# A change to a kernel

A Trainium2 kernel in raw Bass. Each change is traced through the code before it is run; then its result is given, and at the end why.

## The inputs

From the reference program:

~~~python
D_MODEL = 1024
BATCH = 1
SEQ = 256
DEPTH = 2
FOX_HEADS = 8
FOX_HEAD_DIM = 64
FOX_WIDTH = FOX_HEADS * FOX_HEAD_DIM
MLA_HEADS = 8
MLA_NOPE_DIM = 64
MLA_ROPE_DIM = 32
MLA_V_DIM = 64
MLA_WIDTH = MLA_HEADS * MLA_V_DIM
D_MIX = FOX_WIDTH + MLA_WIDTH
Q_LORA_RANK = 256
KV_LORA_RANK = 128
ROPE_THETA = 10000.0
IN_WIDTH = 3 * FOX_WIDTH + FOX_HEADS + Q_LORA_RANK + KV_LORA_RANK + MLA_ROPE_DIM
Q_BLOCK = 128
N_GROUPS = 8
EXPERTS_PER_GROUP = 4
N_EXPERTS = N_GROUPS * EXPERTS_PER_GROUP
TOP_K_IN_GROUP = 2
D_EXPERT = 256
EXPERT_BLOCK = 128
NORM_EPS = 1e-6
MIX_WIDTH = D_MODEL // 2
RET_HEAD_DIM = 128
RET_HEADS = MIX_WIDTH // RET_HEAD_DIM
RET_CHUNK = 128
ROPE_BASE = 10000.0
RWKV_HEAD_DIM = 64
RWKV_HEADS = MIX_WIDTH // RWKV_HEAD_DIM
DECAY_LORA = 64
AAA_LORA = 64
GATE_LORA = 128
CONV_WIDTH = 3
N_BRANCHES = 3
RET_COLS = 4 * MIX_WIDTH
RWKV_COLS = 3 * MIX_WIDTH + DECAY_LORA + AAA_LORA + GATE_LORA
CONV_COLS = 3 * MIX_WIDTH
N_GROUPS_2 = 4
TOP_K = 2
def setup_inputs(seed=0):
    out = dict(first_inputs(seed))
    for name, value in second_inputs(seed + 1).items():
        if name != "x":
            out[name + "_2"] = value
    return out
def setup_inputs(seed=0):
    import zlib
    import numpy as np
    out = dict(_drawn_inputs(seed))
    spreads = {}
    factors = {'q_norm': 2.889,
     'norm1_g_2': 3.206,
     'norm2_g_2': 3.994,
     'final_norm_g_2': 8.601,
     'b_ada_2': 2.672,
     'b_gate_2': 8.0,
     'ret_gn_g_2': 8.0,
     'rwkv_k_k_2': 17.804,
     'rwkv_gn_g_2': 29.979,
     'b_router_group_2': 22.755,
     'b_router_expert_2': 7.081}
    for name, (base, spread) in spreads.items():
        noise = np.random.default_rng([zlib.crc32(name.encode()), seed]).standard_normal(out[name].shape)
        drawn = base * np.exp(spread * noise) if base else spread * noise
        out[name] = __import__('jax').numpy.asarray(drawn.astype(out[name].dtype))
    for name, factor in factors.items():
        out[name] = (out[name] * factor).astype(out[name].dtype)
    return out
~~~

## The kernel

This version passes the check below. Parts that the changes do not touch are left out, as marked.

~~~python
from contextlib import ExitStack
import numpy as np
import concourse.bass as bass
from concourse import mybir
F32 = mybir.dt.float32
I32 = mybir.dt.int32
ALU = mybir.AluOpType
ACT = mybir.ActivationFunctionType
AX = mybir.AxisListType.X
P = 128
L = 2
T = 256
TT = T // P
D = 1024
KT = D // P
HEADS = 8
HD = 64
NOPE, ROPE = 64, 32
QKD = NOPE + ROPE
QR, KVR = 256, 128
REST = HEADS + QR + KVR + ROPE
NE = 32
NG1, NG2 = 8, 4
F1, F2 = 256, 512
MW = 512
MT = MW // P
RH = 4
CH = 32
NCH = P // CH
EPS, HEPS, REPS = 1e-6, 1e-5, 64e-5
# ... lines 31 to 33 left out
UQ_N, UKV_N = HEADS * QKD, HEADS * 2 * HD
CONST = {}
def constants():
    p = np.arange(P)
    cols = []
    def put(name, a):
        a = np.asarray(a, np.float32).reshape(P, -1)
        at = sum(c.shape[1] for c in cols)
# ... lines 42 to 54 left out
    lg = np.log1p(-np.exp2(-5.0 - np.arange(RH, dtype=np.float32))).astype(np.float32)
    rel = (p[None, :] - p[:, None]).astype(np.float32)
    scale = np.float32(P ** -0.5)
# ... lines 58 to 60 left out
    at = (p % HD)[:, None]
# ... lines 62 to 85 left out
R1_N, R2_N = NG1 + NE, NG2 + NE
SMALL1 = 2 * UQ_N + UKV_N + KT * R1_N
SMALL2 = 2 * MW + KT * R2_N
RET, RWKV, LORA, CONV, MERGE, OUT2, MOE2 = 0, 4, 7, 8, 11, 20, 22
EXTRA1, EXTRA2 = 3, 4
ADA_CHUNKS, ADA_P1, ADA_HEADS = 12, 4, 2
MOE1 = 6
def build(nc, dram, out):
    ctx = ExitStack()
    with ctx:
        def sb(name, shape, dt=F32):
            return ctx.enter_context(nc.sbuf_tensor(name, shape, dt))
        owners, layer_sems = [ctx], []
        def sem(name):
            s = owners[-1].enter_context(nc.semaphore(name))
            layer_sems.append(s)
            return s
# ... lines 103 to 110 left out
        hT = sb("hT", [P, KT, T])
        xnT = sb("xnT", [P, KT, T])
        cst = sb("cst", [P, CONST_TABLE.shape[1]])
        vec = sb("vec", [P, max(N1, N2)])
        vecg = sb("vecg", [P, NV])
        row = sb("row", [1, 64])
        small = sb("small", [P, SMALL1])
        rope_tab = sb("rope_tab", [P, 2, TT, ROPE // 2])
        ret_tab = sb("ret_tab", [P, 2, TT, P // 2])
        arena = sb("arena", [P, 22016])
        mod = sb("mod", [P, 6 * KT])
        mod_sums = sb("mod_sums", [P, L, 6 * KT])
        gains = sb("gains", [P, 2, KT])
# ... lines 124 to 129 stand in the diff
            a, b = CONST[name]
            return cst[0:n, a:b]
        def V1(name):
            a, b = VEC1[name]
            return vec[:, a:b]
# ... lines 135 to 140 left out
        def ar(at, *shape, n=P):
            size = int(np.prod(shape))
            v = arena[0:n, at:at + size]
            if len(shape) == 2:
                v = v.rearrange("p (a b) -> p a b", a=shape[0])
            if len(shape) == 3:
                v = v.rearrange("p (a b c) -> p a b c", a=shape[0], b=shape[1])
            return v
# ... lines 149 to 157 left out
        def load(sp, n, src, width=SLOT):
# ... lines 159 to 161 left out
        def load_early(sp, n, at, src, width=SLOT):
# ... lines 163 to 187 left out
        def ada_dots(dve, sems, l, ch, i, places, c, js=range(4)):
# ... lines 189 to 197 left out
        def setup():
            in_loaded, x_loaded, c_loaded = sem("in_loaded"), sem("x_loaded"), sem("c_loaded")
            sums = norm_sems("n1a0")
            s_dve = sem("setup_dve")
# ... lines 202 to 265 left out
        sq, rstd = ar(11000, KT, T), ar(11000 + KT * T, T)
        def norm_sems(tag):
            return tuple(sem(f"{tag}_{n}") for n in ("added", "sq", "sum", "root"))
        def norm_squares(act, sems, b, known=False):
            added, sq_ready, sum_ready, root_ready = sems
            nc.scalar.preload_act_table(ACT.Sqrt)
            for q in range(4):
                if not known:
                    act.wait_ge(added, 2 * q + 2)
                nc.scalar.activation(sq[:, 2 * q:2 * q + 2, :], hT[:, 2 * q:2 * q + 2, :], ACT.Square).then_inc(sq_ready, 1)
            act.wait_ge(sum_ready, 1)
            nc.scalar.activation(rstd, b[:, 0:T], ACT.Sqrt, scale=1.0 / D, bias=EPS).then_inc(root_ready, 1)
        def norm_sums(pe, sems, b, ks=range(KT)):
            added, sq_ready, sum_ready, root_ready = sems
            for k in ks:
                pe.wait_ge(sq_ready, k // 2 + 1)
                last = nc.tensor.matmul(b[:, 0:T], K("ones"), sq[:, k, :], start=k == 0, stop=k == KT - 1)
                if k == KT - 1:
                    last.then_inc(sum_ready, 1)
        def norm_rstd(dve, sems):
            added, sq_ready, sum_ready, root_ready = sems
            dve.wait_ge(root_ready, 1)
            nc.vector.reciprocal(rstd, rstd)
        def norm_scale(dve, scaled, gain, dest):
            for k in range(KT):
                last = nc.vector.scalar_tensor_tensor(dest[:, k, :], hT[:, k, :], gain[:, k:k + 1], rstd, ALU.mult, ALU.mult)
                if scaled is not None:
                    last.then_inc(scaled, 1)
        def norm_shift(act, scaled, shifted, shift):
# ... lines 295 to 300 stand in the diff
        latn = ar(3920, TT, QR + KVR)
        cqT, ckvT = ar(4688, 2, T), ar(5200, T)
# ... lines 303 to 310 left out
        wr1 = small[:, 2 * UQ_N + UKV_N:SMALL1].rearrange("p (k n) -> p k n", k=KT)
        def moe1_chunk(l, n):
            return dram["w_exp1"][l, n - MOE1]
        def project1(l, ada):
            scaled = sem("n1a_scaled")
# ... lines 316 to 347 left out
                                    nc.tensor.matmul(o[:, 0:HEADS], K("ones", 1), row[0:1, 0:HEADS], start=False, stop=False)
# ... lines 349 to 371 left out
        def latents():
            sq_ready, ms_ready, root_ready, lat_ready, turned, lat_T, q_ready, kv_ready, kv_ready2, q_in_sbuf, forget_e, forget_l = (
                sem(f"lat_{n}") for n in ("sq", "ms", "root", "lat", "turned", "T", "q", "kv", "kv2", "qsb", "fe", "fl"))
            s_dve = sem("lat_dve")
# ... lines 376 to 459 left out
                                last = nc.tensor.transpose(bank[b][0:QKD, T * i + P * t:T * i + P * t + P], src[:, t, 2 * (b % 4) + i, :], K("ident"))
# ... lines 461 to 471 left out
        def attention():
# ... lines 473 to 493 left out
            with nc.Block() as block:
# ... lines 495 to 531 left out
                                last = nc.tensor.transpose(bank[2 + n % 2][:, P * k:P * k + P], zb[n % 6][:, P * k:P * k + P], K("ident"))
# ... lines 533 to 560 left out
                    nc.gpsimd.tensor_tensor(pick, K("ones").unsqueeze(1).broadcast_to([P, HEADS // 2, P]), K("pair").unsqueeze(2).broadcast_to([P, HEADS // 2, P]),
                                            ALU.mult).then_inc(pick_ready, 1)
# ... lines 563 to 603 left out
                def _(act):
# ... lines 605 to 609 left out
                    def to_sbuf(n):
# ... lines 611 to 613 left out
                        nc.scalar.copy(pT[n % 4], bank[2 + n % 2][:, 0:COLS]).then_inc(pT_ready, 1)
                    nc.scalar.preload_act_table(ACT.Exp)
                    for n in range(NH + 3):
                        if n < NH:
                            exps(n)
                        if n == 1:
                            act.wait_ge(decay_made, 1)
# ... lines 621 to 639 stand in the diff
                def _(act):
                    nc.scalar.preload_act_table_set("natural_log_exp_and_others")
                    for b in range(4):
                        act.wait_ge(sums_ready, b + 1)
# ... lines 644 to 650 stand in the diff
                        pe.wait_ge(sq_ready, b + 1)
                        nc.tensor.matmul(bank[b][:, :], K("blk64"), heads[:, 2 * b:2 * b + 2, :], start=True, stop=True).then_inc(sums_ready, 1)
                    for n in range(4, 6):
                        arrived(pe, n)
                        w = chunk(n, KT, MW)
                        for j in range(4):
                            if n == 5 and j == 3:
                                pe.wait_ge(norms[0], 1)
                            for k in range(KT):
                                if n == 4 and j == 0:
                                    pe.wait_ge(mix_ready, k + 1)
# ... lines 662 to 671 stand in the diff
                        dve.wait_ge(rstd_ready, j // 2 + 1)
                        nc.vector.scalar_tensor_tensor(mixT[:, j, :], mixT[:, j, :], gain[:, j:j + 1], heads[:, j, :], ALU.mult,
                                                       ALU.mult).then_inc(mix_ready, 1)
                    for n in range(4, 6):
                        for i in range(4):
                            j = 4 * (n - 4) + i
                            if j in (1, 3):
                                a = j // 2
                                ada_dots(dve, ada, 0, L * ADA_P1 + ADA_HEADS * l + a, ADA_P1 + a, places, c_all)
                            if i < 3:
                                dve.wait_ge(proj_ready, 3 * (n - 4) + i + 1)
# ... lines 683 to 689 stand in the diff
        rT, kT, vT = (ar(4096 + 1024 * i, MT, T) for i in range(3))
        lowT = ar(7168, 2, T)
        convT = small[:, SMALL2:SMALL2 + 1024].rearrange("p (j t) -> p j t", j=MT)
        y_ret, y_rwkv, y_conv = (ar(10752 + 1024 * i, MT, T) for i in range(3))
        lora_wa, lora_g = small[:, 0:MW], small[:, MW:2 * MW]
        wr2 = small[:, 2 * MW:2 * MW + KT * R2_N].rearrange("p (k n) -> p k n", k=KT)
# ... lines 696 to 708 left out
        def head_norm(tag, y, sq, sums, n, eps, gain, finish):
            mean_ready, flat, sq_ready, var_ready, log_ready, rstd_ready = (sem(f"{tag}_{x}") for x in ("mean", "flat", "sq", "var", "log", "rstd"))
            s_dve = sem(f"{tag}_dve")
# ... lines 712 to 751 left out
        def project2(l):
            half_made, taken, mixed_in, scaled, shifted, s_dve = (sem(f"p2_{n}") for n in ("half", "taken", "mixed", "scaled", "shifted", "dve"))
            rot_ready, turned, tr_ready, s_made, st_ready, o_made, o_taken = (sem(f"ret_{n}") for n in ("rot", "turned", "tr", "s", "st", "o", "taken"))
            mean_made, flat_ready, sq_ready, var_made, log_ready, rstd_ready = (sem(f"nret_{n}") for n in ("mean", "flat", "sq", "var", "log", "rstd"))
            low_shifted, low_ready, lora_made, w_ready, a_ready, g_ready, kk_ready, kk_sq, ss_made, ms_ready, kk_log, kn_ready = (
                sem(f"wkv_{n}") for n in ("lowsh", "low", "lora", "w", "a", "g", "kk", "kksq", "ss", "ms", "kklog", "kn"))
            ex_in, cum_ready, rk_ready, rk_made, bonus_ready, q_ready, ends_in, tok_turned = (
                sem(f"wkv_{n}") for n in ("exin", "cum", "rk", "rksum", "bonus", "q", "endsin", "turned"))
            mu, cw = V2("rwkv_mu_2"), V2("conv_w_2")
            gain = V2("ret_gn_g_2")
# ... lines 762 to 768 left out
            sumT, sq = y_rwkv, ar(16896, MT, T)
# ... lines 770 to 827 left out
                                last = nc.tensor.transpose(bank[4 + i][:, P * h:P * h + P], x[:, P * h:P * h + P], K("ident"))
# ... lines 829 to 833 left out
                            last = nc.tensor.transpose(bank[4][:, P * h:P * h + P], qd[:, h, :], K("ident"))
# ... lines 835 to 857 left out
                            nc.tensor.matmul(bank[6 + i][:, :], K("ones"), y_ret[:, 2 * i:2 * i + 2, :], start=True, stop=True).then_inc(mean_made, 1)
# ... lines 859 to 861 left out
                            nc.tensor.matmul(bank[4 + i][:, :], K("ones"), nsq[:, 2 * i:2 * i + 2, :], start=True, stop=True).then_inc(var_made, 1)
# ... lines 863 to 885 left out
                                last = nc.tensor.transpose(bank[4 + b][:, P * j:P * j + P], x, K("ident"))
# ... lines 887 to 1090 left out
        def rwkv_solve():
# ... lines 1092 to 1096 left out
                sem(f"chn_{n}") for n in ("turned", "tokact", "tokdve", "gsin", "gtmade", "gs", "next", "state", "rs", "yset", "ymade"))
# ... lines 1098 to 1118 left out
            with nc.Block() as block:
# ... lines 1120 to 1160 left out
                                last = nc.tensor.transpose(bank[(3, 7)[t]][:, P * j:P * j + P], x[:, j, P * t:P * t + P], K("ident"))
# ... lines 1162 to 1194 left out
                                last = nc.tensor.transpose(bank[4 * t + w][:, P * j:P * j + P], fin[t][:, j, P * w:P * w + P], K("ident"))
# ... lines 1196 to 1313 left out
                def _(dve):
# ... lines 1315 to 1372 left out
                    def next_state(n):
                        at = 256 * (n // NCH)
                        dve.wait_ge(next_made, n + 1)
                        nc.vector.tensor_copy(S[n + 1], bank[(2, 3, 6, 7)[n % NCH]][:, at:at + 256].rearrange("p (q m) -> p q m", q=4)).then_inc(state_ready, 1)
                    next_state(0)
                    for t in range(TT):
                        dve.wait_ge(fin_turned, t + 1)
                        rs = qrT[:, :, t, 1, :]
                        nc.vector.tensor_tensor(rs, rs, wide(bank[4 * t][:, :], MT), ALU.add).then_inc(rs_ready, 1)
                    for n in range(1, NN - 1):
                        next_state(n)
                        if n == NCH:
# ... lines 1385 to 1387 left out
                            nc.vector.tensor_tensor(y, y, wide(bank[0][:, :], MT)[:, :, CH:P], ALU.add)
                    dve.wait_ge(y_set, 2)
                    dve.wait_ge(y_made, 2)
# ... lines 1391 to 1396 stand in the diff
            ada, c_in, c_ready = ada_sems(), sem("mrg_c"), sem("mrg_cready")
            ahead = l + 1 < L
            places, c_raw, c_now = (512, 4608), ar(8704, D), ar(9728, D)
            sg = ar(13824, 4, T)
            tmp = ar(0, 2, T)
            with nc.Block() as block:
                @block.sync
                def _(sp):
                    if ahead:
                        sp.dma_start(c_raw, dram["c_row"]).then_inc(c_in, 16)
# ... lines 1407 to 1435 left out
                def _(act):
# ... lines 1437 to 1439 left out
                    for i in range(3):
                        for d in range(KT):
# ... lines 1442 to 1448 left out
                            nc.scalar.activation(sg[:, m % 4, :], bank[m % 8][:, 0:T], ACT.Sigmoid, bias=V2("b_gate_2")[:, m:m + 1]).then_inc(gate_ready, 1)
                @block.vector
                def _(dve):
# ... lines 1452 to 1455 left out
                    for m in range(3 * KT):
# ... lines 1457 to 1462 left out
                            nc.vector.tensor_tensor(merged[:, d, :], sg[:, m % 4, :], bank[m % 8][:, T:2 * T], ALU.mult).then_inc(taken, 1)
                        else:
# ... lines 1465 to 1477 stand in the diff
                def _(pe):
                    for n in range(OUT2, OUT2 + 2):
# ... lines 1480 to 1504 stand in the diff
        WIN = 32
        QUAD = 4
        NQ = NE // QUAD
        ROUNDS = T // WIN
        ITEMS = NQ + 2 * T // WIN
        xtok = ar(0, TT, D)
        Xw = xnT[:, 0:4, :].rearrange("p a (b s) -> p (a b) s", s=P)
        Yw = xnT[:, 4:8, :].rearrange("p a t -> p (a t)")
        silu, hid = ar(2048, F2), ar(2560, F2)
        hidT = ar(3072, F2 // P, P)
        onehot, gw = ar(3584, TT, P), ar(3840, TT, P)
        gwT = ar(4096, T)
        rank_tab = ar(4352, ROUNDS * NE * TT)
# ... lines 1518 to 1540 stand in the diff
            kept = per_turn - held
            r0 = n0 - held
            def ar(o, *shape, n=P):
                size = int(np.prod(shape))
                v = (arena[0:n, o:o + size] if shared else small[0:n, o - at + SMALL2:o - at + SMALL2 + size])
                if len(shape) == 2:
# ... lines 1547 to 1553 stand in the diff
            v8 = ar(at + 520, TT, 8)
            d21 = ar(at + 540, TT, 1)
            count = ar(at + 560, NE)
            most, rounds, cum = (ar(at + 600 + 8 * i, NQ) for i in range(3))
# ... lines 1558 to 1562 left out
            gather_banks = (bank[6], bank[7])
# ... lines 1564 to 1568 left out
            def used(eng, it, n):
                eng.wait_ge(w_used(), it * per_turn + (n0 + n + 1))
            def rows(e):
                return slice(WIN * e, WIN * e + WIN)
            with nc.Block() as block:
                @block.sync
# ... lines 1575 to 1584 stand in the diff
                        sp.dma_start(ring[:, place(n0 + n), :], feed(0, n)).then_inc(w_loaded((n0 + n) % RING), 16)
                    sp.wait_ge(tables_ready, 1)
                    if after:
                        vectors_early(sp, *after, 1 - turn[0])
                    if per_turn == RING:
                        for q in range(1, NQ):
                            last_item = sp.value_load(offs[0:1, LAST_AT + q - 1:LAST_AT + q], min_val=0, max_val=ITEMS * per_turn)
                            for n in range(EXTRA1 if q == 1 else 0, RING):
                                sp.wait_ge(w_used(), last_item + (n0 + n + 1))
                                fetch(q, n)
                        past_end = sp.value_load(offs[0:1, LAST_AT + NQ - 1:LAST_AT + NQ], min_val=0, max_val=ITEMS * per_turn) + per_turn
                    else:
                        n_items = items(sp)
                        q = sp.value_load(offs[0:1, QUAD_AT + 1:QUAD_AT + 2], min_val=0, max_val=NQ - 1)
                        for n in range(per_turn):
                            sp.wait_ge(w_used(), per_turn + (n0 + n - RING + 1) - (held if n < RING else 0))
                            fetch(q, n)
                        with sp.Fori(2, n_items) as it:
                            q = sp.value_load(offs[0:1, bass.ds(QUAD_AT + it, 1)], min_val=0, max_val=NQ - 1)
                            for n in range(per_turn):
                                sp.wait_ge(w_used(), it * per_turn + (n0 + n - RING + 1))
                                fetch(q, n)
                        past_end = n_items * per_turn
                    if after:
                        ahead = first_chunks(*after)
                        for n in range(RING):
                            sp.wait_ge(w_used(), past_end + (n0 + n - RING + 1))
                            load_early(sp, n, place(r0 + n), *ahead[n])
                @block.tensor
                def _(pe):
# ... lines 1615 to 1641 stand in the diff
                    nc.tensor.matmul(o[:, NE:2 * NE], K("ones"), sel[:, 0, :], start=True, stop=False)
                    nc.tensor.matmul(o[:, NE:2 * NE], tri[:, T + P:2 * T], sel[:, 1, :], start=False, stop=True)
                    for t in range(TT):
                        last = nc.tensor.matmul(o[:, 2 * NE:3 * NE], K("ones"), sel[:, t, :], start=t == 0, stop=t == TT - 1)
                    last.then_inc(rank_ready, 1)
# ... lines 1647 to 1654 left out
                    def combine(ready=None):
                        for d in range(KT):
# ... lines 1657 to 1662 stand in the diff
                        if first_item:
                            loads = 0
                        elif per_turn == RING:
                            loads = pe.value_load(offs[0:1, bass.ds(LOADS_AT + it, 1)], min_val=0, max_val=16 * NQ)
                        else:
                            loads = it * (16 * per_turn // RING)
                        def here(n):
                            if first_item and n >= kept:
                                pe.wait_ge(extra_in, 16 * extras)
                                return extra[spots[n - kept]]
                            if first_item and held:
                                pe.wait_ge(w_loaded((n0 + n) % RING), 16 * ((n0 + n) // RING + 1))
                                return ring[:, place(n0 + n), :]
# ... lines 1676 to 1687 stand in the diff
                                for e in range(QUAD):
                                    at = MW * (QUAD * (k % 2) + e)
                                    last = nc.tensor.matmul(o[rows(e), :], Xw[:, k, rows(e)], w[:, at:at + MW], start=k == 0, stop=k == KT - 1)
# ... lines 1691 to 1700 left out
                            last = nc.tensor.transpose(gate_bank[:, P * j:P * j + P], hid[:, P * j:P * j + P], K("ident"))
# ... lines 1702 to 1704 left out
                            last = nc.tensor.transpose(y0_bank[:, P * t:P * t + P], gw[:, t, :], K("ident"))
# ... lines 1706 to 1708 left out
                        for j in range(ft):
                            n = n_gu + j
                            w = here(n)
                            for half, o in ((1, y1_bank), (0, y0_bank)):
                                for e in range(QUAD):
                                    at = D * e + MW * half
# ... lines 1715 to 1719 left out
                    pe.wait_ge(tables_ready, 1)
# ... lines 1721 to 1726 left out
                    combine(sum_ready)
                    norm_sums(pe, norms, bank[4])
                @block.scalar
# ... lines 1730 to 1757 stand in the diff
                        if more:
                            act.wait_ge(low_gathered, it + 2)
                            take_low()
                        act.wait_ge(hid_turned, it + 1)
                        nc.scalar.copy(hidT[:, 0:ft, :], gate_bank[:, 0:f].rearrange("p (j s) -> p j s", j=ft)).then_inc(hidT_ready, 1)
                        act.wait_ge(y1_done, it + 1)
                        nc.scalar.copy(Yw[:, MW:D], y1_bank[:, :]).then_inc(y1_taken, 1)
                    item(0, True)
                    act.wait_ge(tables_ready, 1)
# ... lines 1767 to 1770 left out
                    norm_squares(act, norms, bank[4])
                @block.gpsimd
# ... lines 1773 to 1779 stand in the diff
                        last_item = pool.value_load(offs[0:1, LAST_AT:LAST_AT + 1], min_val=0, max_val=ITEMS * per_turn)
                        for n in range(EXTRA1):
                            pool.wait_ge(extra_in, 16 * extras)
                            pool.wait_ge(w_used(), last_item + (n0 + n + 1))
                            nc.gpsimd.tensor_copy(ring[:, place(r0 + n), :], extra[spots[n]]).then_inc(w_loaded(slot(n)), 16)
                @block.vector
                def _(dve):
                    then = step(dve, s_dve)
                    def slots_of(ranks):
                        return nc.vector.tensor_tensor(onehot.rearrange("p t (e s) -> p t e s", e=QUAD), iota.unsqueeze(1).unsqueeze(1).broadcast_to([P, TT, QUAD, WIN]),
                                                       ranks.rearrange("p (t e) -> p t e", t=TT).unsqueeze(3).broadcast_to([P, TT, QUAD, WIN]), ALU.is_equal).then_inc(onehot_ready, 1)
                    def weigh(gates):
# ... lines 1792 to 1803 stand in the diff
                    dve.wait_ge(gs_ready, 1)
                    then(nc.vector.tensor_scalar(pen, gs, 0.0, -BIG, ALU.is_lt, ALU.mult))
                    then(nc.vector.tensor_tensor(z.rearrange("p t (g e) -> p t g e", g=ng), e.rearrange("p t (g e) -> p t g e", g=ng),
# ... lines 1807 to 1809 left out
                    nc.vector.tensor_tensor(sel, z, v8[:, :, 1:2].broadcast_to([P, TT, NE]), ALU.is_ge).then_inc(sel_ready, 1)
                    nc.vector.tensor_tensor(zs, z, v8[:, :, 0:1].broadcast_to([P, TT, NE]), ALU.subtract).then_inc(zs_ready, 1)
                    nc.vector.tensor_tensor(d21, v8[:, :, 1:2], v8[:, :, 0:1], ALU.subtract).then_inc(zs_ready, 1)
                    dve.wait_ge(sel_ready, 1)
                    dve.wait_ge(rank_ready, 1)
# ... lines 1815 to 1817 left out
                    nc.vector.tensor_copy(count, bank[5][:, 2 * NE:3 * NE]).then_inc(y0_taken, 1)
# ... lines 1819 to 1833 left out
                    then(nc.vector.tensor_tensor_scan(cum, K("ones")[:, 0:NQ], rounds, 0.0, ALU.mult, ALU.add))
# ... lines 1835 to 1899 left out
        def final_norm1():
            norms = norm_sems("nf")
# ... lines 1902 to 1912 left out
        def store():
            scaled, stored = sem("nf2_scaled"), sem("out_stored")
            with nc.Block() as block:
# ... lines 1916 to 1919 left out
                def _(sp):
                    for i in range(4):
                        sp.wait_ge(scaled, 2 * i + 2)
                        sp.dma_start(out[:, 2 * i:2 * i + 2, :], hT[:, 2 * i:2 * i + 2, :]).then_inc(stored, 16)
                    sp.wait_ge(stored, 64)
        setup()
        for l in range(L):
            with ExitStack() as stack:
                owners.append(stack)
                layer_sems.clear()
                ada = ada_sems()
                project1(l, ada)
# ... lines 1932 to 1939 stand in the diff
        for l in range(L):
            with ExitStack() as stack:
                owners.append(stack)
                layer_sems.clear()
                project2(l)
# ... lines 1945 to 1952 stand in the diff
def columns(a):
    a = np.asarray(a)
# ... lines 1955 to 1970 left out
def layouts(i):
# ... lines 1972 to 1987 left out
    ada = i["w_ada_2"].reshape(L, D, -1, 4, P)
# ... lines 1989 to 2000 left out
def kernel(**inputs):
# ... lines 2002 to 2005 left out
    dram = {n: nc.dram_tensor(f"in_{n}", a.shape, mybir.dt.from_np(a.dtype), kind="ExternalInput").ap() for n, a in arrays.items()}
# ... lines 2007 to 2011 left out
~~~

## The check

Each version is built for the chip and then run in the instruction-level simulator with its race detector on. The run must end, and the outputs must be finite and agree with the reference within bounds. A version can fail by a data race, a semaphore race, a deadlock, NaN or inf, wrong values, a read of memory that it has not written, or a refusal by the build. The simulator fills memory that was never written with NaN and refuses most reads of bytes that still belong to an earlier tile. The race detector takes semaphore waits and drains, with what follows from them, as order. Queue order serves between TensorE's matmuls and transposes, except in the row-tile case below; on another engine it does not order a compute instruction's write after an earlier compute instruction's read, whatever the distance. It also counts as data races, when nothing orders them, two engines on one PSUM bank and 32-partition quadrant, reads included; two matmuls from different row tiles of one tiling mode into one bank and quadrant; and two Pool instructions in which different Q7 cores both read or both write the same 16 partitions, the cores being counted from each operand's start partition. A wait on an engine's compute instruction covers its earlier compute instructions. Most reads of SBUF or PSUM bytes last written under another tensor's name are refused, padding included.

## Change 1, to the kernel above

~~~diff
--- before.py
+++ after.py
@@ -124,6 +124,7 @@
         offs = sb("offs", [P, 112], I32)
         meta = sb("meta", [P, 2], I32)
         spare = sb("spare", [P, 2])
+        root_tok = sb("root_tok", [P, TT])[:, :]
         pc = sb("pc", [P, MT, TT * NCH])
         bank = [ctx.enter_context(nc.psum_tensor(f"bank{i}", [P, 512], F32)) for i in range(8)]
         def K(name, n=P):
@@ -295,6 +296,34 @@
             for k in range(KT):
                 act.wait_ge(scaled, k + 1)
                 nc.scalar.activation(xnT[:, k, :], xnT[:, k, :], ACT.Identity, bias=shift[:, k:k + 1]).then_inc(shifted, 1)
+        def route_squares(act, sems, sq, nr):
+            added, sq_ready, sum_ready, root_ready = sems
+            nc.scalar.preload_act_table(ACT.Sqrt)
+            for q in range(3):
+                act.wait_ge(added, 2 * q + 2)
+                nc.scalar.activation(sq[:, 2 * q:2 * q + 2, :], hT[:, 2 * q:2 * q + 2, :], ACT.Square).then_inc(sq_ready, 1)
+            for d in range(6, KT):
+                act.wait_ge(added, d + 1)
+                nc.scalar.activation(sq[:, d, :], hT[:, d, :], ACT.Square).then_inc(sq_ready, 1)
+            act.wait_ge(sum_ready, 1)
+            nc.scalar.activation(root_tok, bank[4][:, 2 * nr:2 * nr + TT], ACT.Sqrt, scale=1.0 / D, bias=EPS).then_inc(root_ready, 1)
+        def route_sums(pe, sems, sq, w, nr, ds, first):
+            added, sq_ready, sum_ready, root_ready = sems
+            o = bank[4]
+            for d in ds:
+                pe.wait_ge(added, d + 1)
+                for t in range(TT):
+                    nc.tensor.matmul(o[:, nr * t:nr * t + nr], hT[:, d, P * t:P * t + P], w[:, d, :], start=first and d == 0 and t == 0, stop=d == KT - 1, skip_group_check=True)
+            for d in ds:
+                pe.wait_ge(sq_ready, d // 2 + 1 if d < 6 else d - 2)
+                for t in range(TT):
+                    last = nc.tensor.matmul(o[:, 2 * nr + t:2 * nr + t + 1], sq[:, d, P * t:P * t + P], K("ones")[:, 0:1], start=False, stop=d == KT - 1, skip_group_check=True)
+            if ds[-1] == KT - 1:
+                last.then_inc(sum_ready, 1)
+        def route_root(dve, sems):
+            added, sq_ready, sum_ready, root_ready = sems
+            dve.wait_ge(root_ready, 1)
+            nc.vector.reciprocal(root_tok, root_tok)
         fqT, fkT = ar(0, 4, T), ar(1024, 4, T)
         fv = ar(2048, TT, MW)
         rest = ar(3072, TT, REST)
@@ -621,19 +650,22 @@
                             nc.scalar.copy(decay, bank[5][:, 0:T]).then_inc(decay_ready, 1)
                         if n >= 3:
                             to_sbuf(n - 3)
-        def head_rms_out(l, ada):
+        def head_rms_out(l, ada, extra_in):
             sq_ready, sums_ready, log_ready, rstd_ready, mix_ready, proj_ready = (
                 sem(f"mix_{n}") for n in ("sq", "sums", "log", "rstd", "ready", "proj"))
             norms = norm_sems("n1b")
             heads = ar(4096, KT, T)
             places = (0, 6144)
-            out_bank = lambda j: bank[(4, 5, 6, 7, 1, 2, 3, 4)[j]]
+            out_bank = lambda j: bank[(5, 6, 7, 1, 2, 3, 0, 5)[j]]
+            nr1 = NG1 + NE
+            sq = ar(4096, KT, T)
             gain = vec[:, VEC1["fox_out_norm"][0]:VEC1["mla_out_norm"][1]]
             with nc.Block() as block:
                 @block.sync
                 def _(sp):
                     for i in range(ADA_HEADS):
                         ada_load(sp, ada, 0, L * ADA_P1 + ADA_HEADS * l + i, ADA_P1 + i, places)
+                    sp.dma_start(extra[3], dram["w_exp1"][l, 6 + EXTRA1 - 1]).then_inc(extra_in, 16)
                     for n in range(MOE1 + 4, MOE1 + 6):
                         load(sp, n, moe1_chunk(l, n))
                 @block.scalar
@@ -644,7 +676,7 @@
                         nc.scalar.activation(heads[:, 2 * b:2 * b + 2, :], bank[b][:, :].rearrange("p (a t) -> p a t", a=2), ACT.Ln, scale=1.0 / HD, bias=EPS).then_inc(log_ready, 1)
                         act.wait_ge(log_ready, b + 1)
                         nc.scalar.activation(heads[:, 2 * b:2 * b + 2, :], heads[:, 2 * b:2 * b + 2, :], ACT.Exp, scale=-0.5).then_inc(rstd_ready, 1)
-                    norm_squares(act, norms, bank[0])
+                    route_squares(act, norms, sq, nr1)
                 @block.tensor
                 def _(pe):
                     for b in range(4):
@@ -662,10 +694,15 @@
                                 last = nc.tensor.matmul(out_bank(4 * (n - 4) + j)[:, 0:T], w[:, k, P * j:P * j + P], mixT[:, k, :],
                                                         start=k == 0, stop=k == KT - 1)
                             last.then_inc(w_used() if j == 3 else proj_ready, 1)
-                            if n == 5 and j >= 2:
-                                norm_sums(pe, norms, bank[0], range(4 * (j - 2), 4 * (j - 2) + 4))
+                            if n == 5 and j == 0:
+                                route_sums(pe, norms, sq, wr1, nr1, range(4), True)
+                            if n == 5 and j == 2:
+                                route_sums(pe, norms, sq, wr1, nr1, range(4, 6), True)
+                    route_sums(pe, norms, sq, wr1, nr1, range(6, 8), True)
                 @block.vector
                 def _(dve):
+                    nc.vector.tensor_copy(gains[:, 1, :], V1("ffn_norm"))
+                    nc.vector.tensor_tensor(wr1, wr1, V1("ffn_norm").unsqueeze(2).broadcast_to([P, KT, nr1]), ALU.mult)
                     for b in range(4):
                         nc.vector.tensor_tensor(heads[:, 2 * b:2 * b + 2, :], mixT[:, 2 * b:2 * b + 2, :], mixT[:, 2 * b:2 * b + 2, :], ALU.mult).then_inc(sq_ready, 1)
                     for j in range(KT):
@@ -683,7 +720,7 @@
                             else:
                                 dve.wait_ge(w_used(), n + 1)
                             nc.vector.tensor_tensor(hT[:, j, :], hT[:, j, :], out_bank(j)[:, 0:T], ALU.add).then_inc(norms[0], 1)
-                    norm_rstd(dve, norms)
+                    route_root(dve, norms)
         qt, kt_, vt = (ar(1024 * i, TT, MW) for i in range(3))
         sgT = ar(3072, MT, T)
         mixed = ar(4096, 14, T)
@@ -1391,6 +1428,7 @@
                     y = y_rwkv[:, :, P:T]
                     nc.vector.tensor_tensor(y, y, wide(bank[4][:, :], MT), ALU.add)
         merged = ar(14848, KT, T)
+        route_base = small[:, SMALL2 + 1500:SMALL2 + 1500 + R2_N]
         def merge(l):
             pair_ready, gate_ready, taken, s_dve = sem("mrg_pair"), sem("mrg_gate"), sem("mrg_taken"), sem("mrg_dve")
             ys = (y_ret, y_rwkv, y_conv)
@@ -1465,13 +1503,17 @@
                             nc.vector.tensor_tensor(tmp[:, m % 2, :], sg[:, m % 4, :], bank[m % 8][:, T:2 * T], ALU.mult).then_inc(taken, 1)
                             dve.wait_ge(taken, m + 1)
                             then(nc.vector.tensor_tensor(merged[:, d, :], merged[:, d, :], tmp[:, m % 2, :], ALU.add))
-        def project_out2(l):
-            proj_ready = sem("o2_proj")
+        def project_out2(l, extra_in):
+            proj_ready, wr_ready, base_made, base_taken = sem("o2_proj"), sem("o2_wr"), sem("o2_base"), sem("o2_base_taken")
+            sq = ar(0, KT, T)
+            wr_shift = small[:, SMALL2 + 1200:SMALL2 + 1200 + KT * R2_N].rearrange("p (k n) -> p k n", k=KT)
             out_bank = lambda d: bank[(0, 1, 2, 3, 5, 6, 7, 0)[d]]
             norms = norm_sems("n2b")
             with nc.Block() as block:
                 @block.sync
                 def _(sp):
+                    for e in (0, 1, 3):
+                        sp.dma_start(extra[e], dram["w_exp2"][l, 12 - EXTRA2 + e]).then_inc(extra_in, 16)
                     for n in range(MOE2 + 4, MOE2 + RING):
                         load2(sp, l, n)
                 @block.tensor
@@ -1480,25 +1522,43 @@
                         arrived(pe, n)
                         w = chunk(n, KT, MW)
                         for j in range(4):
+                            if n > OUT2 and j == 2:
+                                pe.wait_ge(base_taken, 1)
                             if n > OUT2 and j == 3:
                                 pe.wait_ge(norms[0], 1)
                             for k in range(KT):
                                 last = nc.tensor.matmul(out_bank(4 * (n - OUT2) + j)[:, 0:T], w[:, k, P * j:P * j + P], merged[:, k, :],
                                                         start=k == 0, stop=k == KT - 1)
                             last.then_inc(w_used() if j == 3 else proj_ready, 1)
-                        norm_sums(pe, norms, bank[4], range(2) if n == OUT2 else range(2, KT))
+                            if n > OUT2 and j == 2:
+                                route_sums(pe, norms, sq, wr2, R2_N, range(2, 6), True)
+                        if n == OUT2:
+                            o = bank[7][:, T:T + R2_N]
+                            nc.tensor.matmul(o, K("ones", 1), row[0:1, 0:R2_N], start=True, stop=False, skip_group_check=True)
+                            pe.wait_ge(wr_ready, 1)
+                            for k in range(KT):
+                                last = nc.tensor.matmul(o, K("ones"), wr_shift[:, k, :], start=False, stop=k == KT - 1, skip_group_check=True)
+                            last.then_inc(base_made, 1)
+                            route_sums(pe, norms, sq, wr2, R2_N, range(2), True)
+                    route_sums(pe, norms, sq, wr2, R2_N, range(6, 8), True)
                 @block.scalar
                 def _(act):
-                    norm_squares(act, norms, bank[4])
+                    route_squares(act, norms, sq, R2_N)
                 @block.vector
                 def _(dve):
+                    nc.vector.tensor_tensor(wr_shift, wr2, mod[:, 24:32].unsqueeze(2).broadcast_to([P, KT, R2_N]), ALU.mult).then_inc(wr_ready, 1)
+                    dve.wait_ge(wr_ready, 1)
+                    nc.vector.tensor_tensor(wr2, wr2, gains[:, 1, :].unsqueeze(2).broadcast_to([P, KT, R2_N]), ALU.mult).then_inc(wr_ready, 1)
                     for d in range(KT):
+                        if d == 4:
+                            dve.wait_ge(base_made, 1)
+                            nc.vector.tensor_copy(route_base, bank[7][:, T:T + R2_N]).then_inc(base_taken, 1)
                         if d % 4 < 3:
                             dve.wait_ge(proj_ready, d // 4 * 3 + d % 4 + 1)
                         else:
                             dve.wait_ge(w_used(), OUT2 + d // 4 + 1)
                         nc.vector.scalar_tensor_tensor(hT[:, d, :], out_bank(d)[:, 0:T], mod[:, 16 + d:17 + d], hT[:, d, :], ALU.mult, ALU.add).then_inc(norms[0], 1)
-                    norm_rstd(dve, norms)
+                    route_root(dve, norms)
         def rwkv_finish(then):
             then(nc.vector.tensor_tensor(y_rwkv, y_rwkv, bonus, ALU.add))
             nc.vector.tensor_tensor(y_rwkv, y_rwkv, gT, ALU.mult)
@@ -1518,23 +1578,20 @@
         gate_tab = ar(4864, (NQ + 1) * QUAD * TT)
         extra = [ar(5632 + SLOT * i, SLOT) for i in range(4)]
         RANK_AT, GATE_AT, LOADS_AT, QUAD_AT, LAST_AT = (i * (ITEMS + 1) for i in range(5))
-        def moe(tag, feed, n0, f, wr, ng, bias_row, gain, shift, gate_col, after):
+        def moe(tag, feed, n0, f, extra_in, early, ng, gain, shift, gate_col, after):
             epg = NE // ng
             nr = ng + NE
             ft = f // P
             shared = f < MW
             per_turn = 3 * QUAD * f // MW
             n_gu = QUAD if shared else 2 * QUAD
-            logits_ready, gs_ready, ge_ready, zs_ready, ze_ready, tok_turned, tok_taken, sel_ready, rank_ready, tables_ready = (
-                sem(f"{tag}_{n}") for n in ("logits", "gs", "ge", "zs", "ze", "turned", "ttaken", "sel", "rank", "tables"))
+            gs_ready, ge_ready, zs_ready, ze_ready, tok_turned, tok_taken, sel_ready, rank_ready, tables_ready = (
+                sem(f"{tag}_{n}") for n in ("gs", "ge", "zs", "ze", "turned", "ttaken", "sel", "rank", "tables"))
             s_dve = sem(f"{tag}_dve")
-            scaled, lgT_ready, lg_turned = (sem(f"{tag}_{n}") for n in ("scaled", "lgT", "lgturned"))
-            shifted = sem(f"{tag}_shifted") if shift is not None else scaled
             norms = norm_sems("nx")
             onehot_ready, low_gathered, high_gathered, low_taken, high_taken, silu_ready, hid_made, hid_turned, hidT_ready, gw_ready, gw_turned, gwT_ready, y1_done, y1_taken, y0_taken, sum_ready = (
                 sem(f"{tag}_{n}") for n in ("onehot", "xlow", "xhigh", "xlowtaken", "xhightaken", "silu", "hid", "hidturned", "hidT", "gw", "gwturned", "gwT", "y1", "y1taken", "y0taken", "sum"))
             at = 13824
-            extra_in = sem(f"{tag}_extra")
             extras = EXTRA1 if shared else EXTRA2
             spots = (0, 1, 3) if shared else (0, 1, 2, 3)
             held = 0 if shared else EXTRA2
@@ -1547,7 +1604,6 @@
                     v = v.rearrange("p (a b) -> p a b", a=shape[0])
                 return v
             lg = ar(at, TT, nr)
-            lgT = ar(at + 1000, T, n=nr)
             gs, ge, pen = (ar(at + 100 + 16 * i, TT, ng) for i in range(3))
             gtop, gsum, coef = (ar(at + 160 + 2 * i, TT, 1) for i in range(3))
             z, zs, ez, sel = (ar(at + 200 + 64 * i, TT, NE) for i in range(4))
@@ -1575,10 +1631,9 @@
                 def _(sp):
                     def fetch(q, n):
                         sp.dma_start(ring[:, place(r0 + n), :], feed(q, n)).then_inc(w_loaded(slot(n)), 16)
-                    for i in range(extras):
-                        e = (0, 2, 3, 1)[i] if not shared else (0, 2, 1)[i]
-                        if e == 1:
-                            sp.wait_ge(scaled, KT)
+                    for e in range(extras):
+                        if e in early:
+                            continue
                         sp.dma_start(extra[spots[e]], feed(1, e) if shared else feed(0, kept + e)).then_inc(extra_in, 16)
                     for n in range(RING, kept):
                         sp.wait_ge(w_used(), n0 + n - RING + 1)
@@ -1615,27 +1670,11 @@
                     def turn_tokens(t):
                         for i in range(2):
                             for k in range(4):
-                                last = nc.tensor.transpose(bank[(6, 7, 4, 5)[2 * t + i]][:, P * k:P * k + P], xnT[:, 4 * i + k, P * t:P * t + P], K("ident"))
+                                last = nc.tensor.transpose(bank[(6, 7, 0, 1)[2 * t + i]][:, P * k:P * k + P], hT[:, 4 * i + k, P * t:P * t + P], K("ident"))
                             last.then_inc(tok_turned, 1)
-                    for b in range(4):
-                        nc.tensor.matmul(bank[b][:, 0:1], K("ones"), K("zeros"), start=True, stop=False, skip_group_check=True)
-                    o = bank[4][0:nr, 0:T]
-                    if bias_row is not None:
-                        for t in range(TT):
-                            nc.tensor.matmul(o[:, P * t:P * t + P], bias_row, K("ones", 1), start=t == 0, stop=False)
-                    for k in range(KT):
-                        pe.wait_ge(shifted, k + 1)
-                        last = nc.tensor.matmul(o, wr[:, k, :], xnT[:, k, :], start=k == 0 and bias_row is None, stop=k == KT - 1)
-                    last.then_inc(logits_ready, 1)
                     turn_tokens(0)
-                    pe.wait_ge(lgT_ready, 1)
-                    for t in range(TT):
-                        last = nc.tensor.transpose(bank[5][:, nr * t:nr * t + nr], lgT[:, P * t:P * t + P], K("ident", nr)[:, 0:nr])
-                    last.then_inc(lg_turned, 1)
-                    pe.wait_ge(s_dve, 1)
                     turn_tokens(1)
                     pe.wait_ge(sel_ready, 1)
-                    pe.wait_ge(tok_taken, 4)
                     tri = K("tri")
                     o = bank[5]
                     nc.tensor.matmul(o[:, 0:NE], tri[:, 0:P], sel[:, 0, :], start=True, stop=True)
@@ -1657,6 +1696,9 @@
                             last = nc.tensor.matmul(bank[d // 2][:, T * (d % 2):T * (d % 2) + T], Yw[:, P * d:P * d + P], gwT, start=False, stop=ready is not None, skip_group_check=True)
                             if ready is not None and d % 2:
                                 last.then_inc(ready, 1)
+                    pe.wait_ge(tok_taken, 4)
+                    for b in range(4):
+                        nc.tensor.matmul(bank[b][:, 0:1], K("ones"), K("zeros"), start=True, stop=False, skip_group_check=True)
                     pe.wait_ge(onehot_ready, 1)
                     gather()
                     def item(it, more, first_item=False):
@@ -1676,12 +1718,13 @@
                             pe.wait_ge(w_loaded(slot(n)), loads + 16 * ((r0 + n) // RING + 1))
                             return ring[:, place(r0 + n), :]
                         pe.wait_ge(low_taken, it + 1)
-                        pe.wait_ge(high_taken, it + 1)
                         pe.wait_ge(y1_taken, it + 1)
                         for o, first in ((gate_bank, 0),) if shared else ((gate_bank, 0), (up_bank, QUAD)):
                             if first:
                                 pe.wait_ge(y0_taken, it + 1)
                             for k in range(KT):
+                                if k == 4 and first == 0:
+                                    pe.wait_ge(high_taken, it + 1)
                                 n = first + k // 2
                                 if k % 2 == 0:
                                     w = here(n)
@@ -1730,28 +1773,28 @@
                 def _(act):
                     def take_token(i):
                         act.wait_ge(tok_turned, i + 1)
-                        nc.scalar.copy(xtok[:, i // 2, MW * (i % 2):MW * (i % 2) + MW], bank[(6, 7, 4, 5)[i]][:, :]).then_inc(tok_taken, 1)
+                        nc.scalar.activation(xtok[:, i // 2, MW * (i % 2):MW * (i % 2) + MW], bank[(6, 7, 0, 1)[i]][:, :], ACT.Copy, scale=root_tok[:, i // 2:i // 2 + 1]).then_inc(tok_taken, 1)
                     def take_low():
-                        return nc.scalar.copy(Xw[:, 0:4, :], gather_banks[0][:, :].rearrange("p (d s) -> p d s", d=4)).then_inc(low_taken, 1)
-                    if shift is not None:
-                        norm_shift(act, scaled, shifted, shift)
-                    act.wait_ge(logits_ready, 1)
-                    nc.scalar.copy(lgT, bank[4][0:nr, 0:T]).then_inc(lgT_ready, 1)
+                        for d in range(4):
+                            at_d = gather_banks[0][:, P * d:P * d + P]
+                            if shift is None:
+                                last = nc.scalar.activation(Xw[:, d, :], at_d, ACT.Copy, scale=gain[:, d:d + 1])
+                            else:
+                                last = nc.scalar.activation(Xw[:, d, :], at_d, ACT.Identity, scale=gain[:, d:d + 1], bias=shift[:, d:d + 1])
+                        last.then_inc(low_taken, 1)
+                    for i in range(4):
+                        take_token(i)
                     nc.scalar.preload_act_table(ACT.Exp)
-                    take_token(0)
-                    take_token(1)
                     act.wait_ge(gs_ready, 1)
                     nc.scalar.activation(ge, gs, ACT.Exp).then_inc(ge_ready, 1)
                     act.wait_ge(zs_ready, 2)
                     nc.scalar.activation(ez, zs, ACT.Exp).then_inc(ze_ready, 1)
                     nc.scalar.activation(d21, d21, ACT.Exp).then_inc(ze_ready, 1)
-                    take_token(2)
-                    take_token(3)
                     act.wait_ge(tok_taken, 4)
                     nc.scalar.copy(spare[:, 0:1], K("zeros")).then_inc(y1_taken, 1)
-                    nc.scalar.preload_act_table(ACT.Silu)
                     act.wait_ge(low_gathered, 1)
                     take_low()
+                    nc.scalar.preload_act_table(ACT.Silu)
                     def item(it, more):
                         used(act, it, QUAD - 1)
                         nc.scalar.activation(silu[:, 0:f], gate_bank[:, 0:f], ACT.Silu).then_inc(silu_ready, 1)
@@ -1773,7 +1816,6 @@
                 def _(pool):
                     nc.gpsimd.memset(gate_tab[:, NE * TT:(NQ + 1) * QUAD * TT], 0.0)
                     nc.gpsimd.memset(gwT, 0.0)
-                    pool.wait_ge(tok_turned, 2 * TT)
                     nc.gpsimd.memset(Yw, 0.0).then_inc(gwT_ready, 1)
                     if shared:
                         pool.wait_ge(tables_ready, 1)
@@ -1792,12 +1834,21 @@
                         return nc.vector.tensor_tensor(gw.rearrange("p t (e s) -> p t e s", e=QUAD), onehot.rearrange("p t (e s) -> p t e s", e=QUAD),
                                                        gates.rearrange("p (t e) -> p t e", t=TT).unsqueeze(3).broadcast_to([P, TT, QUAD, WIN]), ALU.mult).then_inc(gw_ready, 1)
                     def take_high():
-                        return nc.vector.tensor_copy(Xw[:, 4:8, :], gather_banks[1][:, :].rearrange("p (d s) -> p d s", d=4)).then_inc(high_taken, 1)
+                        for d in range(4, KT):
+                            at_d = gather_banks[1][:, P * (d - 4):P * (d - 4) + P]
+                            if shift is None:
+                                last = nc.vector.tensor_scalar(Xw[:, d, :], at_d, gain[:, d:d + 1], None, ALU.mult)
+                            else:
+                                last = nc.vector.tensor_scalar(Xw[:, d, :], at_d, gain[:, d:d + 1], shift[:, d:d + 1], ALU.mult, ALU.add)
+                        last.then_inc(high_taken, 1)
                     def by_quad(x):
                         return x.rearrange("p t (q e) -> p t q e", e=QUAD)
-                    norm_scale(dve, scaled, gain, xnT)
-                    dve.wait_ge(lg_turned, 1)
-                    then(nc.vector.tensor_copy(lg, bank[5][:, 0:TT * nr].rearrange("p (t n) -> p t n", t=TT)))
+                    o = bank[4]
+                    if shift is None:
+                        then(nc.vector.tensor_tensor(lg, o[:, 0:TT * nr].rearrange("p (t n) -> p t n", t=TT), root_tok.unsqueeze(2).broadcast_to([P, TT, nr]), ALU.mult))
+                    else:
+                        for t in range(TT):
+                            then(nc.vector.scalar_tensor_tensor(lg[:, t, :], o[:, nr * t:nr * t + nr], root_tok[:, t:t + 1], route_base, ALU.mult, ALU.add))
                     g, e = lg[:, :, 0:ng], lg[:, :, ng:nr]
                     then(nc.vector.tensor_reduce(gtop, g, AX, ALU.max))
                     nc.vector.tensor_tensor(gs, g, gtop.broadcast_to([P, TT, ng]), ALU.subtract).then_inc(gs_ready, 1)
@@ -1932,8 +1983,9 @@
                 latents()
                 turn_qk()
                 attention()
-                head_rms_out(l, ada)
-                moe("e1", lambda q, n: dram["w_exp1"][l, 6 * q + n], MOE1, F1, wr1, NG1, None, V1("ffn_norm"), None, None, (1, 1) if l + 1 < L else (2, 0))
+                extra_in = sem("extra_in")
+                head_rms_out(l, ada, extra_in)
+                moe("e1", lambda q, n: dram["w_exp1"][l, 6 * q + n], MOE1, F1, extra_in, (2,), NG1, gains[:, 1, :], None, None, (1, 1) if l + 1 < L else (2, 0))
                 next_layer(MOE1)
                 owners.pop()
         final_norm1()
@@ -1945,8 +1997,9 @@
                 rwkv_solve()
                 head_norm("nwkv", y_rwkv, ar(13824, MT, T), "blk64", HD, REPS, V2("rwkv_gn_g_2"), rwkv_finish)
                 merge(l)
-                project_out2(l)
-                moe("e2", lambda q, n: dram["w_exp2"][l, q * 12 + n], MOE2, F2, wr2, NG2, row[0:1, 0:R2_N], gains[:, 1, :], mod[:, 24:32], mod[:, 40:48], (2, l + 1) if l + 1 < L else None)
+                extra_in = sem("extra_in")
+                project_out2(l, extra_in)
+                moe("e2", lambda q, n: dram["w_exp2"][l, q * 12 + n], MOE2, F2, extra_in, (0, 1, 3), NG2, gains[:, 1, :], mod[:, 24:32], mod[:, 40:48], (2, l + 1) if l + 1 < L else None)
                 next_layer(MOE2 - EXTRA2)
                 owners.pop()
         store()
~~~

### Trace

1. Hunks in order:
- `root_tok`: a new [P,2] tensor.
- New `route_squares`, `route_sums`, `route_root`: `sq`, `hT`, bank 4, and the norm semaphores.
- `head_rms_out`: `out_bank` becomes (5,6,7,1,2,3,0,5), `sq` sits at arena 4096, one DMA goes early into `extra[3]`, `gains[:,1,:]` is written, and `wr1` is scaled in place.
- `route_base` in `small`.
- `project_out2`: three early extras, `wr_shift`, a base in bank 7 from column 256, and `wr2` scaled in place.
- `moe`: logits matmuls, `lgT` and the `scaled`/`shifted` chain leave. Tokens are turned from `hT` through banks 6,7,0,1. The `tok_taken` and `high_taken` waits move, and gain and shift move into `take_low`/`take_high`.
- Call sites: new arguments and `extra_in`.

2. Arithmetic of the logits. `lhsT` is `hT[:, d, P*t:...]` and the moving operand is `w[:, d, :]`, so the output is [tokens, nr]. Its row factor 1/rms is `root_tok[:, t]`, one value per partition. For the second MoE, rstd·(h·gain·w) + shift·w + bias is what `scalar_tensor_tensor` forms with `route_base`. The base is ones(1)ᵀ·row plus ones·`wr_shift` over k, which puts the sum on all 128 partitions. The algebra agrees.

3. Do the groups in bank 4 destroy each other? Only d=0, t=0 has `start=True`. By the Trainium skill's PSUM page, that clears the bits of the bank in the written quadrants. Later disjoint columns (nr..2nr, then 2nr and 2nr+1) find clear bits and overwrite, then accumulate. No other start touches bank 4 in either block. The largest column is 2·40+1 = 81.

4. Square counts. `route_squares` raises `sq_ready` to 1, 2, 3 for pairs, then 4 for d=6 and 5 for d=7. `route_sums` waits d//2+1 (1,1,2,2,3,3), then d-2 (4,5). These match. `sum_ready` comes from the last matmul, ACT then reads bank 4, and `route_root` waits `root_ready`.

5. Progress in `head_rms_out`. After n=5, j=0, `range(4)` needs `added` 4. DVE's j=3 waits `w_used` 5, raised by n=4, j=3, and the ada DMAs do not depend on PE here. After n=5, j=2, `range(4,6)` needs 6; j=5 waits `proj_ready` 5, reached at n=5, j=1. The last call needs 8; j=7 waits `w_used` 6, raised just before. No cycle.

6. Banks there. Banks 0 to 3 first hold head sums. PE's n=4, j=0 waits `mix_ready` up to 8, which lies behind `rstd_ready` 4, so every Ln read is over. Bank 5 is reused for index 7 after `norms[0]` ≥ 1, behind DVE's read of index 0. Closed.

7. Does `sq` at 4096..6143 overwrite live `heads`? The first Square waits `added` 2. DVE increments that after all eight `mix_ready` instructions, which read `heads`, and a wait covers earlier instructions. The ada places are 0 and 6144. Those in `merge`, 512 and 4608 with `c_raw` at 8704, show a size of 4096, so neither meets `sq`.

8. `wr1` and `gains[:,1,:]` are written before any `norms[0]` increment, so PE's `added` wait covers `wr1`. The copy in `gains` keeps the gain safe from `vectors_early`, which may reload `vec` inside `moe`. The old read of `wr1` had no further load wait in its block.

9. Early extras. `extra[3]` spans 17920..22015, the end of the arena. The source 6+3-1 = 8 equals feed(1,2). For the second MoE, 12-4+e equals feed(0, 8+e). Totals are 2+1 DMAs (48) and 1+3 (64), matching `16 * extras`. In `project_out2`, `merged` is 14848..16895, inside `extra[2]`, the one not loaded early, and `sq` is 0..2047. Where `mixT` and `c_all` lie is left out, so arena 17920 onwards in `head_rms_out` cannot be proved free from print.

10. `project_out2` progress. PE's base waits `wr_ready` 1, DVE's first instruction. DVE itself waits that before overwriting `wr2`, closing the write after read. `range(2)` needs `added` 2, from `proj_ready` 1 and 2. DVE at d=4 waits `base_made`, already issued on PE ahead of `range(2)`. PE at j=2 waits `base_taken`, before writing index 6 in bank 7. `range(2,6)` needs `added` 6; d=5 waits `proj_ready` 5, raised at j=1. Closed.

11. Space in `small`: SMALL1 = 1536+1024+320 = 2880 and SMALL2 = 1024+288 = 1312. `wr_shift` is 2512..2799 and `route_base` 2812..2847, so both fit and are disjoint. `lg` begins at 1312. The MoE's remaining table offsets are partly left out; the printed ones end near +624, and `lgT` reached +1256.

12. `moe` start. PE turns tokens into 6, 7, 0, 1 without waits, and ACT takes all four. The Xw and Yw halves of `xnT` no longer have a reader to wait for, so Pool's dropped `tok_turned` wait guards nothing. Zeroing banks 0 to 3 and `gather()` come after `tok_taken` 4, covering ACT's reads of 0, 1, 6, 7 and the writes of `xtok`.

13. Does something overwrite bank 4 before DVE reads the logits? PE's later writes follow `sel_ready` and `onehot_ready`, both on DVE after the `lg` reads. Bank 5's rank matmuls have no earlier reader in this block, since `lg_turned` and its copy are gone.

14. `high_taken` moved to k=4 of the gate loop. `Xw[:, 0:4]` comes from `take_low` and `Xw[:, 4:8]` from `take_high`, so k=0..3 needs only `low_taken`. The up loop follows the gate loop. The increments sit on the last of four instructions of each engine, so they cover the others.

15. Operands: ACT Copy with a [P,1] scale, Identity with scale and bias, and VectorE `tensor_scalar` with one PSUM input and fp32 pointer scalars. The Trainium skill's ScalarE page allows per-partition scale pointers and says cheap functions such as copy and identity are in every set. `take_high` and `take_low` now return nothing; printed calls to `take_low` do not use the result, while the call to `take_high` is left out.

16. Empty slots now hold shift instead of zero in the second MoE. Their gate in `gw` is zero, so `combine` adds zero times a finite value.

17. Forecast: every printed count, bank and address closes. The riskiest new access is the turned tokens in banks 0 and 1 beside the zeroing matmuls, closed by `pe.wait_ge(tok_taken, 4)`. What remains is the unprinted arena layout under `extra[3]`. A pass is expected.

Verdict before the run: it passes the check (chance of passing: 80 in 100).

### Result

The version passed the check.

## Why change 1 passed

A near version failed with a data race:

~~~text
RaceCondition: Single-core race (core 0)
WRITE(vec) without proper synchronization with prior op READ(vec) which is Activation instruction #109, but this WRITE is only synchronized with Activation instructions through #107. The current op is SDMA packets on HWDGE queue of SP (qSPDynamicHW) engines 0,1,2,3,4,5,6,7,8,9,10,11,12,13,14,15 (#30 on engine 0).
Prior Instruction I-1957 : ACT Activation wait:S[e1_xlow]>=1 out=[dt.float32@xnT_set:[[2048, 128], [1, 128]]] in=[dt.float32@bank6_set:[[512, 128], [1, 128]], 0, dt.float32@vec_set+19:[[142, 128], [1, 1]], 0] func=ActivationFunctionType.Copy 
[cut]
~~~

From that version to this one:

~~~diff
--- before.py
+++ after.py
@@ -702,4 +702,5 @@
                 @block.vector
                 def _(dve):
+                    nc.vector.tensor_copy(gains[:, 1, :], V1("ffn_norm"))
                     nc.vector.tensor_tensor(wr1, wr1, V1("ffn_norm").unsqueeze(2).broadcast_to([P, KT, nr1]), ALU.mult)
                     for b in range(4):
@@ -1985,5 +1986,5 @@
                 extra_in = sem("extra_in")
                 head_rms_out(l, ada, extra_in)
-                moe("e1", lambda q, n: dram["w_exp1"][l, 6 * q + n], MOE1, F1, extra_in, (2,), NG1, V1("ffn_norm"), None, None, (1, 1) if l + 1 < L else (2, 0))
+                moe("e1", lambda q, n: dram["w_exp1"][l, 6 * q + n], MOE1, F1, extra_in, (2,), NG1, gains[:, 1, :], None, None, (1, 1) if l + 1 < L else (2, 0))
                 next_layer(MOE1)
                 owners.pop()
~~~

The place that nearly broke is the norm gain of the first MoE. Before the change only `norm_scale` used `V1("ffn_norm")` as a gain, at the start of the MoE's vector stream, ahead of the routing work; where `tables_ready` rises is not printed. Now `take_low` and `take_high` use `gain[:, d:d + 1]` after the gathers. The sync queue meanwhile does `sp.wait_ge(tables_ready, 1)` and then `vectors_early(sp, *after, 1 - turn[0])`, whose body is not printed; the message shows a DMA of that queue writing `vec`.

The near version passed `V1("ffn_norm")`, a view of `vec`. Its message names Activation #109, a Copy from bank 6 into `xnT` with scale `vec_set+19`, waiting `e1_xlow`: the first instruction of `take_low`. The DMA write was ordered only through #107. `take_high` read the same view on VectorE; its call is left out and the message does not name it, so whether the DMA was ordered after it is not shown.

Here `nc.vector.tensor_copy(gains[:, 1, :], V1("ffn_norm"))` runs on VectorE in `head_rms_out`, and the call passes `gains[:, 1, :]`, which that DMA does not write. The rule, from the check: a write must be ordered after another engine's earlier read of the same bytes, by a wait or a drain or what follows from them.

On a chip. No chip run of this version is shown, and a pass in the simulator leaves that open.

The trace in hindsight. Step 8 decided it: the copy "keeps the gain safe from `vectors_early`", though it gave the reason in one clause and did not name the late readers `take_low` and `take_high`. Step 17 put the main risk elsewhere, in banks 0 and 1.

The counts recompute: 48 and 64 for the extras, 2880 and 1312 for `small`, column 81 in bank 4, `w_used` 5 and 6.

Step 5's "the ada DMAs do not depend on PE here" rests on left-out lines, as do the layout in step 9, the remaining tables in step 11 and the `take_high` call in step 15. The pass settles, for the simulator, the open doubt about arena 17920 onwards.

To carry over. When a scale moves from an early pass into a later per-item read, check whether a prefetch DMA rewrites its source buffer and which wait orders that DMA after the new last reader.
